# A change to a kernel

A Trainium2 kernel in raw Bass. Each change is traced through the code before it is run; then its result is given, and at the end why.

## The inputs

From the reference program:

~~~python
D_MODEL = 1024
BATCH = 1
SEQ = 512
DEPTH = 2
DEC_BATCH = 8
DEC_SEQ = 4
PAST_LEN = 4096
PAGE_SIZE = 128
MIX_WIDTH = D_MODEL
H_GLA = 4
DV_GLA = (MIX_WIDTH // 2) // H_GLA
DK_GLA = DV_GLA // 2
GATE_RANK = 16
GATE_TEMP = 16.0
H_RET = 4
DK_RET = (MIX_WIDTH // 2) // H_RET
DV_RET = DK_RET
D_FF = ((8 * D_MODEL // 3 + 127) // 128) * 128
CHUNK = 64
ROPE_BASE = 10000.0
EPS = 1e-6
PROJ_SIZES = (H_GLA * DK_GLA, H_GLA * DK_GLA, H_GLA * DV_GLA, H_GLA * DV_GLA, GATE_RANK,
              H_RET * DK_RET, H_RET * DK_RET, H_RET * DV_RET, H_RET * DV_RET)
PROJ_COLS = sum(PROJ_SIZES)
kernel_name = "hymba_gla_retnet_macaron_step"
_drawn_inputs = setup_inputs
def setup_inputs(seed: int = 0) -> dict:
    key = jax.random.key(seed)
    ks = jax.random.split(key, 16)
    f = jnp.float32
    nrm = lambda k, shape, s: jax.random.normal(k, shape, f) * s
    return {
        "x_prompt": nrm(ks[0], (BATCH, SEQ, D_MODEL), 1.0),
        "x_sample": nrm(ks[1], (DEC_BATCH, DEC_SEQ, D_MODEL), 1.0),
        "state_gla": nrm(ks[2], (DEPTH, DEC_BATCH, H_GLA, DK_GLA, DV_GLA), 2.0),
        "state_ret": nrm(ks[3], (DEPTH, DEC_BATCH, H_RET, DK_RET, DV_RET), 2.0),
        "norm_g": 1.0 + nrm(ks[4], (DEPTH, 6, D_MODEL), 0.05),
        "w1_gu": nrm(ks[5], (DEPTH, D_MODEL, 2 * D_FF), D_MODEL ** -0.5),
        "w1_down": nrm(ks[6], (DEPTH, D_FF, D_MODEL), D_FF ** -0.5),
        "w2_gu": nrm(ks[7], (DEPTH, D_MODEL, 2 * D_FF), D_MODEL ** -0.5),
        "w2_down": nrm(ks[8], (DEPTH, D_FF, D_MODEL), D_FF ** -0.5),
        "w_in": nrm(ks[9], (DEPTH, D_MODEL, PROJ_COLS), D_MODEL ** -0.5),
        "w_a2": nrm(ks[10], (DEPTH, GATE_RANK, H_GLA * DK_GLA), GATE_RANK ** -0.5),
        "b_a": nrm(ks[11], (DEPTH, H_GLA * DK_GLA), 0.1),
        "gn_gla": 1.0 + nrm(ks[12], (DEPTH, H_GLA * DV_GLA), 0.05),
        "gn_ret": 1.0 + nrm(ks[13], (DEPTH, H_RET * DV_RET), 0.05),
        "w_out": nrm(ks[14], (DEPTH, MIX_WIDTH, D_MODEL), MIX_WIDTH ** -0.5),
    }
def setup_inputs(seed=0):
    import zlib
    import numpy as np
    out = dict(_drawn_inputs(seed))
    spreads = {}
    factors = {}
    for name, (base, spread) in spreads.items():
        noise = np.random.default_rng([zlib.crc32(name.encode()), seed]).standard_normal(out[name].shape)
        drawn = base * np.exp(spread * noise) if base else spread * noise
        out[name] = __import__('jax').numpy.asarray(drawn.astype(out[name].dtype))
    for name, factor in factors.items():
        out[name] = (out[name] * factor).astype(out[name].dtype)
    return out
~~~

## The kernel

This version passes the check below. Parts that the changes do not touch are left out, as marked.

~~~python
from contextlib import ExitStack
import concourse.bass as bass
from concourse import mybir
F32 = mybir.dt.float32
F32R = mybir.dt.float32r
U8 = mybir.dt.uint8
ALU = mybir.AluOpType
ACT = mybir.ActivationFunctionType
AX = mybir.AxisListType
P = 128
EPS = 1e-6
LN_EXP = "natural_log_exp_and_others"
GATE_TEMP = 16.0
SPLIT_SLOTS = 4
UNITS = 4
UNIT_KT = 8
# ... lines 17 to 21 left out
        self.sem, self.per = sem, per_layer
# ... lines 23 to 32 left out
def trunk_kernel(nc, x_prompt, x_sample, state_gla, state_ret, norm_g, w1_gu, w1_down, w2_gu, w2_down,
                 w_in, w_a2, b_a, gn_gla, gn_ret, w_out, consts, masks,
                 y_prompt, y_sample, gla_p, ret_p, gla_s, ret_s, gammas):
    DEPTH, NS, HG, DKG, DV = state_gla.shape
# ... lines 37 to 39 left out
    TS = NS * DS
    T = TP + TS
    HALF = T // 2
    TA = 2 * CH
    TOK = (slice(0, TA), slice(TA, T))
    KD = D // P
    KP = KD // 2
    FF = w1_down.shape[1]
    KF = FF // P
    GR = w_a2.shape[1]
    NCH = TP // CH
    HA = HG + HR
    QT = HG * DKG // P
    NN = norm_g.shape[1]
    DOWN_KT = [(KF + UNITS - 1 - u) // UNITS for u in range(UNITS)]
    FULL_KT = [KD] * UNITS
    HELD_UNITS = (0, 1, 2)
    HELD = sum(DOWN_KT[u] for u in HELD_UNITS)
    cc, _ = const_layout(HR, T, TS, NS)
# ... lines 59 to 69 left out
    IN_GROUPS = (("qk_a", 0), ("q_r", RET_Q), ("k_r", RET_K), ("v_a", GLA_V), ("v_r", RET_V),
                 ("g_a", GLA_G), ("g_r", RET_G))
    NIN = 1 + UNITS * len(IN_GROUPS)
    UP_GROUPS, DOWN_GROUPS, OUT_GROUPS = KF // 2, KD, KD // UNITS
    UP = (0, UP_GROUPS + DOWN_GROUPS + len(IN_GROUPS) + OUT_GROUPS)
    DOWN = (UP[0] + UP_GROUPS, UP[1] + UP_GROUPS)
    WIN = DOWN[0] + DOWN_GROUPS
    WOUT = WIN + len(IN_GROUPS)
    GROUPS = DOWN[1] + DOWN_GROUPS
# ... lines 79 to 88 left out
    ROT0 = 1 + UNITS
    V_LAST = 5 * UNITS
    G0 = V_LAST + 1
    S = NCH
    QUADS = P // TS
    KR, KG = HR * P, QT * P
    IN_ORDER = (1, 2, 3, 0) + tuple(range(4, NIN))
    IN_BANK = [6, 0, 2, 4] + [2 * (t % 2) for t in range(4, NIN)]
# ... lines 97 to 103 stand in the diff
    BACK_S_AT = 6
    DELTAS_BEHIND = {1: (0, 1), 2: (2, 3), 3: (4,), 4: (5, 6), 5: (7,)}
    UPDATE_ORDER = tuple(range(HG, HA)) + tuple(range(HG))
    with ExitStack() as ctx:
# ... lines 108 to 111 left out
        def sig(name, per_layer):
            return Signal(sem(name), per_layer)
        def overlay(*tensors):
            out = []
            with ExitStack() as place:
                for name, shape, dt in tensors:
                    out.append(place.enter_context(nc.sbuf_tensor(name, shape, dt)))
            return out
        x = sb("x", [P, KD, T])
        raw = sb("raw", [P, UNITS, UNIT_KT, P])
        w_hi = sb("w_hi", [P, SPLIT_SLOTS, UNIT_KT // 2, P], F32R)
        w_lo = sb("w_lo", [P, SPLIT_SLOTS, UNIT_KT // 2, P], F32R)
# ... lines 124 to 134 left out
        xs_hi, xs_lo = overlay(("xs_hi", [P, KD, T], F32R), ("xs_lo", [P, KD, T], F32R))
        y, = overlay(("y", [P, KD, T], F32))
        _, held = overlay(("ahead_of_held", [P, KD * T], F32), ("held", [P, HELD, 2, P], F32R))
        ret_state, gla_state, v_gla_s, v_split, k_split = overlay(
# ... lines 139 to 141 left out
        _, v_spread, k_spread = overlay(
# ... lines 143 to 145 left out
        h_hi, h_lo = overlay(("h_hi", [P, KF, T], F32R), ("h_lo", [P, KF, T], F32R))
        x_tok, vec_rows, mask_rows = overlay(("x_tok", [P, NCH + 1, D], F32), ("vec_rows", [P, P], F32),
                                             ("mask_rows", [P, masks.shape[1]], F32))
        y_tok, = overlay(("y_tok", [P, NCH + 1, D], F32))
        (qk_a, b_cum, e_buf, k_lvl, _, q_dec, k_dec, v_t, g_t, q_r, k_r, a_gla, a_gla_s, a_ret_s,
         w_a2_sb) = overlay(
            ("qk_a", [P, 2 * QT, T], F32), ("b_cum", [P, QT, T], F32), ("e_buf", [P, QT, T], F32),
            ("k_lvl", [P, QT, T], F32), ("spare", [P, QT, HALF], F32),
# ... lines 154 to 161 left out
        v_tok, k_tok, a_ret, s_ret, o_tok, rms, v_ret_s = overlay(
# ... lines 163 to 167 left out
        v_rows, = overlay(("v_rows", [P, 2, HA, P], F32R))
        _, y_out, o_lo, o_hi = overlay(("ahead_of_v_t", [P, 7 * QT * T + QT * HALF], F32), ("y_out", [P, KD, T], F32),
                                       ("o_lo", [P, HA, T], F32R), ("o_hi", [P, HA, T], F32R))
        assert KD == HA == 2 * HR
        _, x_sq = overlay(("ahead_of_g_t", [P, (7 * QT + HA) * T + QT * HALF], F32), ("x_sq", [P, KD, T], F32))
# ... lines 173 to 178 stand in the diff
        q_ret_s = v_tok[:, 0].rearrange("p h v -> p (h v)")[:, 0:HR * QW].rearrange("p (h t) -> p h t", t=QW)
        def v_by_batch(i):
            return v_rows[:, (i + 1) % 2].rearrange("p h v -> p (h v)")[:, 0:NS * DV].rearrange("p (b v) -> p b v", b=NS)
        ps = ctx.enter_context(nc.psum_tensor("ps", [P, 8, 512], F32))
# ... lines 183 to 191 left out
        def c(name, parts=P):
            a, b = cc[name]
            return cst[0:parts, a:b]
# ... lines 195 to 203 left out
        raw_ready = [sem(f"raw_ready{i}") for i in range(UNITS)]
# ... lines 205 to 207 left out
        split_used = [sem(f"split_used{i}") for i in range(SPLIT_SLOTS)]
        x_turned = sem("x_turned")
        s_zeroed = sem("s_zeroed")
        w_a2_loaded, a_loaded = sem("w_a2_loaded"), sem("a_loaded")
# ... lines 212 to 218 stand in the diff
        y_sq, y_read = sig("y_sq", 3 * KD + 4), sig("y_read", 3 * KD + 4)
        acc_step = sig("acc_step", 3 * (KD - 2))
        post_sum, post_log, post_ready = sig("post_sum", 3 * 2), sig("post_log", 3 * 2), sig("post_ready", 3 * 2)
        x_ready = sig("x_ready", 3 * 2 * KP)
        y_scaled = sig("y_scaled", 3 * 2 * KP)
        gate_scaled, up_scaled = sig("gate_scaled", 2 * KF), sig("up_scaled", 2 * KF)
        gate_silu, h_prod = sig("gate_silu", 2 * KF), sig("h_prod", 2 * KF)
        hh_ready, h_ready = sig("hh_ready", 2 * KF), sig("h_ready", 2 * KF)
        in_read = sig("in_read", NIN)
        z_ready, z_abs, z_min = sig("z_ready", 1), sig("z_abs", 1), sig("z_min", 1)
        z_exp, z_ln, log_gate, b_ready = sig("z_exp", 1), sig("z_ln", 1), sig("log_gate", 1), sig("b_ready", 1)
        swapped, rot_parts, rotated = sig("swapped", 2 * HR), sig("rot_parts", 2 * HR), sig("rotated", 2 * HR)
        silu_done = sig("silu_done", HA)
        diff_ready, exp_ready, prod_ready = sig("diff_ready", NL + 1), sig("exp_ready", NL + 2), sig("prod_ready", NL + 2)
        diag_prod = sig("diag_prod", 1)
        scores_ready, scores_taken, a_zeroed = sig("scores_ready", NL + 2), sig("scores_taken", NL + 2), sig("a_zeroed", 1)
        NSTEP = NCH + 1
        turned, v_tok_ready, k_tok_ready = sig("turned", NSTEP + 1), sig("v_tok_ready", NCH), sig("k_tok_ready", NCH)
        qd_ready, q_zeroed, q_masked = sig("qd_ready", NCH - 1), sig("q_zeroed", 1), sig("q_masked", 1)
        ret_scores, a_ret_ready = sig("ret_scores", NSTEP), sig("a_ret_ready", NSTEP)
        state_delta, state_ready = sig("state_delta", NCH), sig("state_ready", NCH)
        o_ready, o_sq, o_ms = sig("o_ready", NSTEP), sig("o_sq", NSTEP), sig("o_ms", NSTEP)
        o_log, o_root, o_normed = sig("o_log", NSTEP), sig("o_root", NSTEP), sig("o_normed", NSTEP)
        o_turned, o_gated = sig("o_turned", NSTEP), sig("o_gated", NSTEP - 1)
        first_copied, first_gated = sig("first_copied", 1), sig("first_gated", 1)
        rows_spread = sig("rows_spread", 1)
        k_decayed, k_high, k_low = sig("k_decayed", 1), sig("k_high", 1), sig("k_low", 1)
        v_high, v_low = sig("v_high", 2), sig("v_low", 2)
        v_masked, s_delta, s_updated = sig("v_masked", HA), sig("s_delta", HA), sig("s_updated", HA)
        states_stored, states_loaded = sem("states_stored"), sem("states_loaded")
        oh_ready, ol_ready = sig("oh_ready", 3 * HA), sig("ol_ready", 3 * HA)
# ... lines 250 to 257 left out
        def wait(eng, signal, l, i):
            eng.wait_ge(signal.sem, signal.at(l, i))
        def split_slot(u, half):
            return 2 * (u % 2) + half
        def half_units(kt):
            return (0, 0, (kt + 1) // 2), (1, (kt + 1) // 2, kt // 2)
        UNIT_ORDER = tuple((u, half) for u in range(UNITS) for half in range(2))
        PAIR_ORDER = ((0, 0), (1, 0), (0, 1), (1, 1)) + UNIT_ORDER[4:]
        def wait_unit(eng, g, u):
            eng.wait_ge(split_used[split_slot(u, 1)], 2 * g + (u // 2 + 2))
        def wait_in_tile(eng, l, t):
            wait_unit(eng, l * GROUPS + (WIN + (t - 1) // UNITS), (t - 1) % UNITS)
# ... lines 270 to 274 left out
        STATS_BEHIND = {(l, q): (l, q - 1) if q else (l - 1, 2) for l in range(DEPTH) for q in range(3) if l or q}
        def wait_x(eng, l, q, a, k):
            if l == 0 and q == 0:
# ... lines 278 to 286 stand in the diff
            s = split_slot(u, half)
            return w_hi[:, s, 0:n, :], w_lo[:, s, 0:n, :]
        def ahead_of_wait(eng):
# ... lines 290 to 297 left out
        def _(sp):
# ... lines 299 to 303 left out
            def unit(g, u, rows, kt):
                sp.wait_ge(split_ready[split_slot(u, 1)], 2 * g + (u // 2 + 1))
                sp.sem_inc(units_issued, 1)
                sp.dma_start(raw[:, u, 0:kt, :], rows.rearrange("(k p) m -> p k m", p=P)).then_inc(raw_ready[u], 16)
            def k_parts(g, w, l, cols, kts):
                k0 = 0
                for u in range(UNITS):
                    unit(g, u, w[l, k0 * P:(k0 + kts[u]) * P, cols], kts[u])
                    k0 += kts[u]
            def ffn(l, f, w_gu, w_down):
                with sp.Fori(0, UP_GROUPS) as i:
                    for u in range(UNITS):
                        unit(l * GROUPS + UP[f] + i, u, w_gu[l, :, bass.ds(i * (2 * P) + (u // 2 * P + u % 2 * FF), P)], KD)
                with sp.Fori(0, DOWN_GROUPS) as m:
                    k_parts(l * GROUPS + DOWN[f] + m, w_down, l, bass.ds(m * P, P), DOWN_KT)
            with sp.Fori(0, DEPTH) as l:
                ffn(l, 0, w1_gu, w1_down)
                for j, (_, col) in enumerate(IN_GROUPS):
                    for u in range(UNITS):
                        unit(l * GROUPS + (WIN + j), u, w_in[l, :, col + u * P:col + (u + 1) * P], KD)
                for j in range(OUT_GROUPS):
                    for u in range(UNITS):
                        unit(l * GROUPS + (WOUT + j), u, w_out[l, :, j * (UNITS * P) + u * P:j * (UNITS * P) + (u + 1) * P], KD)
# ... lines 327 to 345 left out
            sp.wait_ge(stored, 4 * 16)
        @block.gpsimd
        def _(pool):
# ... lines 349 to 358 stand in the diff
            def spread_sample(l):
                wait(pool, in_read, l, NIN - 1)
                for n, src, dst in ((HA, v_t, v_spread), (HR, k_r, k_spread[:, 0:HR, :]), (QT, k_dec, k_spread[:, HR:HR + QT, :])):
# ... lines 362 to 364 left out
            def mask_queries(l):
                pool.wait_ge(tables_loaded, 16)
                wait(pool, o_ready, l, NCH - 2)
                pool.sem_inc(mask_begun, 1)
# ... lines 369 to 378 left out
                            src[:, :, t0:t0 + nb * DS].rearrange("p h (b t) -> p h b t", b=nb),
                            scale.broadcast_to([P, n, nb, DS]), ALU.mult)
# ... lines 381 to 387 stand in the diff
                        group(l * GROUPS + DOWN[f] + i, DOWN_KT)
                    group(l * GROUPS + DOWN[f] + KD - 1, DOWN_KT, keep=HELD_UNITS)
                    if f == 0:
# ... lines 391 to 403 stand in the diff
                pe.sem_inc(split_used[s], 1)
            def wait_split(g, u, half):
                pe.wait_ge(split_ready[split_slot(u, half)], 2 * g + (u // 2 + 3))
            def products(wh, wl, hi, lo, kx, bank, start, stop, parts=(0, 1)):
                for n, (w, v) in enumerate(((wh, hi), (wh, lo), (wl, hi))):
                    for a in parts:
                        mm = pe.matmul(bank_part(bank, a), w, v[:, kx, TOK[a]], start=(start and n == 0),
                                       stop=(stop and n == 2))
                return mm
            def unit(g, u, kt, hi, lo, k0, bank, first, last, before_k=None, halves=(0, 1)):
                for half, h0, n in half_units(kt):
                    if half not in halves:
                        continue
                    s = split_slot(u, half)
                    wait_split(g, u, half)
                    for k in range(n):
                        if before_k:
                            before_k(k0 + h0 + k)
                        mm = products(w_hi[:, s, k, :], w_lo[:, s, k, :], hi, lo, k0 + h0 + k, bank, first and h0 + k == 0, last and h0 + k == kt - 1)
                    mm.then_inc(split_used[s], 1)
            def keep_clock_up(n, bank):
                for _ in range(n):
                    pe.matmul(ps[:, bank, 0:2 * P], ones, cst[:, 0:2 * P], start=True, stop=True)
            def pre_stats(l, q):
                wait(pe, xsq_step, l, q * KP + KP - 1)
                for cols, place in STATS_PLACE:
                    mm = pe.matmul(place, ones, x_sq[:, 0, cols], start=True, stop=True)
                mm.then_inc(pre_sum.sem, 1)
            def up_chunk(g, par):
                for j in range(2):
                    unit(g, 2 * par + j, KD, xs_hi, xs_lo, 0, 4 * par + 2 * j, True, True)
            def first_three(l, q, g0):
                for a in range(2):
                    for half, k0, n in half_units(KD):
                        if a == 0:
# ... lines 439 to 444 stand in the diff
                                mm = products(w_hi[:, s, k, :], w_lo[:, s, k, :], xs_hi, xs_lo, k0 + k, 2 * j,
# ... lines 446 to 453 stand in the diff
                        for k in range(n):
                            mm = products(w_third[:, k0 + k, 0, :], w_third[:, k0 + k, 1, :], xs_hi, xs_lo, k0 + k, 4,
                                          k0 + k == 0, k0 + k == KD - 1, parts=(a,))
                        if a == 1:
                            mm.then_inc(split_used[split_slot(2, half)], 1)
            def ffn(l, f):
                g0 = l * GROUPS + UP[f]
                if f == 1:
                    wait(pe, s_updated, l, HA - 1)
# ... lines 463 to 471 stand in the diff
                        up_chunk(g0 + i, par)
                wait(pe, up_scaled, l, f * KF + KF - 2)
                def down_tile(m, par, before_k=None):
                    k0 = 0
                    for u in range(UNITS):
                        unit(l * GROUPS + DOWN[f] + m, u, DOWN_KT[u], h_hi, h_lo, k0, 2 * par, u == 0, u == UNITS - 1,
                             before_k=before_k)
                        k0 += DOWN_KT[u]
                down_tile(0, 0, before_k=lambda k: wait(pe, h_ready, l, f * KF + k))
                down_tile(1, 1)
                with pe.Fori(1, DOWN_GROUPS // 2 - 1) as i:
                    for par in range(2):
                        pe.wait_ge(y_read.sem, l * y_read.per + i * 2 + (Y_AT[2 * f] + par - 1))
                        down_tile(i * 2 + par, par)
                wait(pe, y_read, l, Y_AT[2 * f] + KD - 4)
                down_tile(KD - 2, 0)
                wait(pe, y_read, l, Y_AT[2 * f] + KD - 3)
                last_down_tile(l, f)
            def last_down_tile(l, f):
                g = l * GROUPS + DOWN[f] + KD - 1
                starts = [sum(DOWN_KT[:u]) for u in range(UNITS)]
                for a, order in ((0, (0, 1, 2, 3)), (1, (3, 0, 1, 2))):
                    for u in order:
                        for half, h0, n in half_units(DOWN_KT[u]):
                            s = split_slot(u, half)
                            if a == 0:
                                wait_split(g, u, half)
                            wh, wl = weight_place(u, half, h0, n, u in HELD_UNITS)
                            for k in range(n):
                                kx = starts[u] + h0 + k
                                mm = products(wh[:, k, :], wl[:, k, :], h_hi, h_lo, kx, 2, u == order[0] and h0 + k == 0,
                                              u == order[-1] and h0 + k == DOWN_KT[u] - 1, parts=(a,))
                                if k == n - 1 and a == (0 if u in HELD_UNITS else 1):
                                    mm.then_inc(split_used[s], 1)
                        if a == 1 and u in HELD_UNITS:
                            mm.then_inc(held_used.sem, 1)
                        if a == 1 and u == order[0]:
                            post_stats(l, 2 * f, 0)
                    if a == 0:
                        mm.then_inc(part_done.sem, 1)
            def post_stats(l, q, a):
                wait(pe, acc_step, l, q * (KD - 2) + KD - 3)
                pe.matmul(bank_part(4, a), ones, acc[:, TOK[a]], start=True, stop=False)
                wait(pe, y_sq, l, Y_AT[q] + KD - 1 + (a if q != 1 else 2 * a))
                if q == 1 and a == 1:
                    pe.matmul(bank_part(4, a), ones, sq[:, (KD - 2) % 2, TOK[a]], start=False, stop=False)
                pe.matmul(bank_part(4, a), ones, sq[:, (KD - 1) % 2, TOK[a]], start=False, stop=True)\
                    .then_inc(post_sum.sem, 1)
            def in_tile(l, t, halves=(0, 1)):
                j, u = (t - 1) // UNITS, (t - 1) % UNITS
                if t >= 4 and 0 in halves:
                    wait(pe, in_read, l, t - 2 if t >= 6 else t - 4)
                unit(l * GROUPS + (WIN + j), u, KD, xs_hi, xs_lo, 0, IN_BANK[t], True, True, halves=halves)
# ... lines 525 to 531 stand in the diff
                            mm = pe.matmul(bank_part(IN_BANK[0], a)[0:2 * GR], a_w[:, k, :], v[:, k, TOK[a]],
                                           start=(k == 0 and n == 0), stop=(k == KD - 1 and n == 1))
                mm.then_inc(a_done.sem, 1)
# ... lines 535 to 542 left out
            def level_scores(l, n):
# ... lines 544 to 557 left out
                if m < DS:
                    wait(pe, scores_taken, l, n - 1)
                    pe.sem_inc(sample_begun, 1)
                    for hh in range(QT):
                        for p in range(2):
                            rows = slice(p * DKG, (p + 1) * DKG)
                            mm = pe.matmul(ps[0:TS, 4 + 2 * ((n + 1) % 2) + p, hh * TS // 2:(hh + 1) * TS // 2],
                                           k_lvl[rows, hh, TP:T], q_lvl[rows, hh, TP // 2:HALF], start=True, stop=True)
                mm.then_inc(scores_ready.sem, 1)
            def diagonal_scores(l, sample):
                wait(pe, diag_prod, l, 0)
                wait(pe, scores_taken, l, NL if sample else NL - 1)
                pe.sem_inc(sample_begun, 1)
# ... lines 571 to 597 left out
            def turn_sample(l, part):
                b0 = BANK0[S]
                if part == 0:
# ... lines 601 to 604 left out
                for h in range(HG):
                    pe.transpose(ps[:, b0 + part, h * P:(h + 1) * P], v_spread[:, part * HG + h, :], ident)
                for i in range(QT if part else HR):
                    mm = pe.transpose(ps[:, b0 + 2 + part, i * P:(i + 1) * P], k_spread[:, part * HR + i, :], ident)
# ... lines 609 to 671 left out
            def out_sample(l, heads):
                if heads[0] == 0:
                    wait(pe, q_masked, l, 0)
                    pe.wait_ge(states_loaded, l * STATE_LOADS + STATE_LOADS)
                    pe.sem_inc(sample_begun, 1)
# ... lines 677 to 737 left out
            def first_out_pair(l):
                g = l * GROUPS + WOUT
                for half, k0, n in half_units(KD):
                    for j in range(2):
                        wait_split(g, j, half)
                    for k in range(n):
                        if k0 + k == BACK_S_AT:
                            back(l, S)
                        wait(pe, ol_ready, l, k0 + k)
                        for j in range(2):
                            s = split_slot(j, half)
                            products(w_hi[:, s, k, :], w_lo[:, s, k, :], o_hi, o_lo, k0 + k, 4 + 2 * j, k0 + k == 0,
                                     k0 + k == KD - 1, parts=(0,))
                for j in range(2):
                    for half, k0, n in half_units(KD):
                        s = split_slot(j, half)
                        for k in range(n):
                            wait(pe, ol_ready, l, 2 * HA + k0 + k)
                            mm = products(w_hi[:, s, k, :], w_lo[:, s, k, :], o_hi, o_lo, k0 + k, 4 + 2 * j, k0 + k == 0,
                                          k0 + k == KD - 1, parts=(1,))
                        mm.then_inc(split_used[s], 1)
            def out_projection(l):
                first_out_pair(l)
                for m in range(1, KD - 2):
                    if m > 1:
                        wait(pe, y_read, l, Y_AT[1] + m - 2)
                        unit(l * GROUPS + (WOUT + m // UNITS), m % UNITS, KD, o_hi, o_lo, 0, 4 + 2 * (m % 2), True, True)
                    for i in DELTAS_BEHIND[m]:
# ... lines 766 to 801 stand in the diff
                mm = pe.transpose(ps[:, 4, d * TS:(d + 1) * TS], x_tok[0:TS, NCH, d * P:(d + 1) * P], ident[0:TS, 0:TS])
            mm.then_inc(x_turned, 1)
            for d in range(KD):
# ... lines 805 to 813 left out
            for l in range(DEPTH):
                ffn(l, 0)
                first_three(l, 1, l * GROUPS + WIN)
                gate_tile(l)
                for t in range(UNITS, NIN - 2):
                    in_tile(l, t)
                    if t == UNITS:
# ... lines 821 to 839 left out
            post_stats(DEPTH - 1, 2, 1)
            for a in range(2):
                if a:
                    wait(pe, post_log, DEPTH - 1, 5)
                else:
                    wait(pe, y_read, DEPTH - 1, Y_AT[2] + KD)
# ... lines 846 to 857 left out
        def _(act):
            def pre_high(l, q, a, k):
                wait_x(act, l, q, a, k)
                act.activation(xs_hi[:, k, TOK[a]], x[:, k, TOK[a]], ACT.Copy, scale=gain(l, 2 * q, k))\
# ... lines 862 to 865 left out
                act.activation(dst, src, ACT.Ln, bias=eps, scale=1.0 / D).then_inc(log_sig.sem, 1)
                wait(act, log_sig, l, i)
                act.activation(dst, dst, ACT.Exp, scale=-0.5).then_inc(ready_sig.sem, 1)
# ... lines 869 to 882 stand in the diff
                    split_high(l * GROUPS + (WIN + (t - 1) // UNITS), (t - 1) % UNITS, FULL_KT)
                else:
                    split_high(l * GROUPS + WOUT, t - NIN, FULL_KT)
            def first_group(l, q):
                return l * GROUPS + (UP[0], WIN, UP[1])[q]
            def pre_norm(l, q, first=0):
                g = first_group(l, q)
                for k in range(first, KD):
                    pre_high(l, q, 0, k)
                    if l == 0 and q == 0 and 1 <= k <= 4:
                        split_high(g, (k - 1) % 2, FULL_KT, ((k - 1) // 2,))
                if l == 0 and q == 0:
                    act.dma_start(cst[:, cc["cos"][0]:], consts[:, cc["cos"][0]:]).then_inc(tables_loaded, 16)
# ... lines 896 to 902 stand in the diff
                        pre_square(l, q, k // 2)
                split_high(g, 3, FULL_KT)
                if q != 1:
                    split_high(g + 1, 0, FULL_KT)
# ... lines 907 to 918 left out
            def up_pair(l, f, i, next_kts, units=((0, 1), (2, 3))):
                for par in range(2):
# ... lines 921 to 925 left out
                    for u in units[par]:
                        split_high(l * GROUPS + UP[f] + i + 1, u, next_kts)
            def up(l, f):
                act.preload_act_table(ACT.Silu)
                up_pair(l, f, 0, FULL_KT, units=((1,), (2, 3)))
                with act.Fori(1, UP_GROUPS - 1) as i:
                    up_pair(l, f, i, FULL_KT)
                up_pair(l, f, UP_GROUPS - 1, DOWN_KT)
            def first_units(l, q, units):
                if q == 2 and l == DEPTH - 1:
                    return
                g = first_group(l + q // 2, (q + 1) % 3)
                for u, half in units:
                    split_high(g, u, FULL_KT, (half,))
            def split_before(l, q, g0, m):
                if q != 1:
# ... lines 942 to 957 stand in the diff
                    wait(act, acc_step, l, q * (KD - 2) + max(m - 2, 1) - 1)
                act.activation(sq[:, m % 2, cols], tile, ACT.Square).then_inc(y_sq.sem, 1)
                act.activation(y_buf(q)[:, m, cols], tile, ACT.Copy, scale=post_gain(l, q, m))\
                    .then_inc(y_read.sem, 1)
            def post_norm(l, q, g0, last_unit, after_tile=None):
# ... lines 963 to 967 left out
                for m in range(KD - 1 if q != 1 else KD - 2):
                    split_before(l, q, g0, m)
                    wait_unit(act, *last_unit(g0, m))
                    evict(l, q, m)
                    split_behind(l, q, g0, m)
                    if after_tile:
                        after_tile(l, m)
                if q == 1:
                    first_units(l, q, UNIT_ORDER[0:2])
# ... lines 977 to 994 stand in the diff
                evict(l, q, KD - 1, TOK[0])
                first_units(l, q, UNIT_ORDER[2:4])
# ... lines 997 to 1005 left out
            down_unit = lambda g0, m: (g0 + m, UNITS - 1)
            out_unit = lambda g0, m: (g0 + m // UNITS, m % UNITS)
# ... lines 1008 to 1048 left out
            def take_sample(l, part):
                wait(act, turned, l, S + part)
                bank = ps[:, BANK0[S] + part, :].rearrange("p (h v) -> p h v", v=DV)
                act.activation((v_gla_s, v_ret_s)[part][:, :, :], bank[0:TS], ACT.Copy)
                act.activation(v_split[:, HG * part:HG * part + HG, :], bank, ACT.Copy).then_inc(v_high.sem, 1)
# ... lines 1054 to 1065 left out
            def high_outputs(l, part):
                if part == 0:
                    wait(act, first_gated, l, 0)
                wait(act, o_gated, l, (0, NCH - 2, S - 1)[part])
                for h in range(HA):
                    act.activation(o_hi[:, h, CONV[part]], v_t[:, h, CONV[part]], ACT.Copy, scale=head_gain(l, h))\
                        .then_inc(oh_ready.sem, 1)
            def store_behind(l, m):
                for i in DELTAS_BEHIND.get(m - 1, ()):
# ... lines 1075 to 1099 left out
            for l in range(DEPTH):
                pre_norm(l, 0, 4 if l else 0)
                up(l, 0)
                post_norm(l, 0, l * GROUPS + DOWN[0], down_unit)
                pre_norm(l, 1, 4)
                for t in range(UNITS + 1, SCAN_SLOT + 2):
# ... lines 1106 to 1115 left out
                for t in range(SCAN_SLOT, NIN):
# ... lines 1117 to 1139 left out
                    if t in IN_SLOT_STEPS:
                        kind, c_ = IN_SLOT_STEPS[t]
                        for part in HALF_STEPS.get(kind, (kind,)):
                            act_step(l, part, c_)
# ... lines 1144 to 1159 left out
                post_norm(l, 1, l * GROUPS + WOUT, out_unit, after_tile=store_behind)
                pre_norm(l, 2, AHEAD_OF_6)
                up(l, 1)
                post_norm(l, 2, l * GROUPS + DOWN[1], down_unit)
# ... lines 1164 to 1172 left out
        def _(dve):
            def pre_low(l, q, a, k):
                wait(dve, xh_ready, l, (2 * q + a) * KD + k)
                dve.scalar_tensor_tensor(out=xs_lo[:, k, TOK[a]], in0=x[:, k, TOK[a]], scalar=gain(l, 2 * q, k),
                                         in1=xs_hi[:, k, TOK[a]].bitcast(F32), op0=ALU.mult, op1=ALU.subtract)\
                   .then_inc(xs_ready.sem, 1)
            def add_x_squares(l, q):
                for n, (to, frm, size, ready, step) in enumerate(((0, 2, 2, 1, None), (4, 6, 2, 3, None), (0, 4, 2, None, 1),
                                                                  (0, 1, 1, None, 2))):
                    if ready is not None:
                        wait(dve, xsq_ready, l, q * KP + ready)
                    if step is not None:
# ... lines 1185 to 1187 left out
            def up(l, f):
                with dve.Fori(0, UP_GROUPS) as i:
                    for par in range(2):
                        at = l * gate_scaled.per + i * 2 + (f * KF + par + 1)
                        wait(dve, pre_ready, l, 2 * f)
                        wait_unit(dve, l * GROUPS + UP[f] + i, 2 * par + 1)
# ... lines 1194 to 1205 left out
            def add_squares(l, q, m):
                if m == 0 or m == KD - 1:
                    return
                wait(dve, y_sq, l, Y_AT[q] + m)
# ... lines 1210 to 1214 left out
            def residual(l, q, pre=None):
# ... lines 1216 to 1218 left out
                for a in range(2):
# ... lines 1220 to 1229 left out
                    for j in (0, 2):
# ... lines 1231 to 1234 left out
                        if pre is not None:
# ... lines 1236 to 1239 left out
                if pre is not None:
                    add_x_squares(*pre)
            def take_tile(l, t):
# ... lines 1243 to 1250 left out
                kind, i = IN_GROUPS[(t - 1) // UNITS][0], (t - 1) % UNITS
                out = {"qk_a": qk_a, "v_a": v_t, "q_r": q_r, "k_r": k_r, "v_r": v_t, "g_a": g_t, "g_r": g_t}[kind]
                i += {"v_r": HG, "g_r": HG}.get(kind, 0)
# ... lines 1254 to 1284 left out
            def products(l, s):
                queries, keys = qk_a[:, 0:QT, :], qk_a[:, QT:2 * QT, :]
                j = STEPS.index(s)
                wait(dve, exp_ready, l, j)
                if s == "q":
                    dve.tensor_copy(chunk_decay[:, :, 0:NCH], e_buf[:, :, CH - 1:TP:CH])
                    dve.tensor_copy(chunk_decay[:, :, NCH:NCH + NS], e_buf[:, :, TP + DS - 1:T:DS])
                    dve.tensor_tensor(q_dec[:, :, :], queries, e_buf[:, :, :], ALU.mult).then_inc(prod_ready.sem, 1)
                elif s == "k":
                    dve.tensor_tensor(k_dec[:, :, :], keys, e_buf[:, :, :], ALU.mult).then_inc(prod_ready.sem, 1)
                else:
                    m = LEVELS[s]
                    w = T if m < DS else TP
                    if s:
                        wait(dve, scores_ready, l, s - 1)
                    else:
                        wait(dve, a_zeroed, l, 0)
                    dve.tensor_tensor(k_lvl[:, :, 0:w], keys[:, :, 0:w], e_buf[:, :, 0:w], ALU.mult)
                    dve.tensor_tensor(q_lvl[:, :, 0:w // 2].rearrange("p q (n m) -> p q n m", m=m),
                                      by_block(queries, w, m)[:, :, :, 1, :],
                                      by_block(e_buf, w, m)[:, :, :, 1, :], ALU.mult).then_inc(prod_ready.sem, 1)
# ... lines 1306 to 1346 left out
            def low_values(l, part):
                wait(dve, v_high, l, part)
                low, heads = slice(P // 2, P), slice(HG * part, HG * part + HG)
                dve.tensor_tensor(v_split[low, heads, :], ps[low, BANK0[S] + part, :].rearrange("p (h v) -> p h v", v=DV),
# ... lines 1351 to 1433 left out
            def low_outputs(l, part):
                for h in range(HA):
                    wait(dve, oh_ready, l, part * HA + h)
                    dve.scalar_tensor_tensor(out=o_lo[:, h, CONV[part]], in0=v_t[:, h, CONV[part]], scalar=head_gain(l, h),
                                             in1=o_hi[:, h, CONV[part]].bitcast(F32), op0=ALU.mult, op1=ALU.subtract)\
# ... lines 1439 to 1498 left out
            for l in range(DEPTH):
# ... lines 1500 to 1503 left out
                for t in IN_ORDER:
# ... lines 1505 to 1516 left out
                    if t == UNITS:
# ... lines 1518 to 1535 left out
                    if t in PROD_SLOT:
                        products(l, PROD_SLOT[t])
# ... lines 1538 to 1543 left out
                    if t in IN_SLOT_STEPS:
                        kind, c_ = IN_SLOT_STEPS[t]
                        for part in HALF_STEPS.get(kind, (kind,)):
# ... lines 1547 to 1597 left out
def _tables(np, HR, DKR, TP, NS, DS):
    TS = NS * DS
    T = TP + TS
    cols, n = const_layout(HR, T, TS, NS)
    tab = np.zeros((P, n), np.float32)
    def put(name, a):
        lo, hi = cols[name]
# ... lines 1605 to 1607 left out
    half = DKR // 2
# ... lines 1609 to 1624 left out
    keep = np.ones((P, T))
# ... lines 1626 to 1630 left out
    parts = []
# ... lines 1632 to 1634 left out
    parts.append(np.eye(CH, dtype=bool))
    return tab, np.concatenate(parts, 1).astype(np.float32), [float(g) for g in gam]
def kernel(**inputs):
# ... lines 1638 to 1644 left out
    DEPTH, NS, HG, DKG, DV = given["state_gla"].shape
# ... lines 1646 to 1659 left out
~~~

## The check

Each version is built for the chip and then run in the instruction-level simulator with its race detector on. The run must end, and the outputs must be finite and agree with the reference within bounds. A version can fail by a data race, a semaphore race, a deadlock, NaN or inf, wrong values, a read of memory that it has not written, or a refusal by the build. The simulator fills memory that was never written with NaN and refuses most reads of bytes that still belong to an earlier tile.

## Change 1, to the kernel above

~~~diff
--- before.py
+++ after.py
@@ -97,7 +97,8 @@
     IN_SLOT_STEPS = {23: ("turn", 0), 24: ("scores", 0), 25: ("out", 0), 26: ("turn", 1)}
     HALF_STEPS = {"out": ("squares", "root"), "scores": ("scores", "state")}
     TURN_BANKS = (7, 4, 5)
-    WARM_UP, AHEAD_OF_6 = 7, 2
+    WARM_UP, AHEAD_OF_6 = 7, 4
+    STATS_AT, SUMS_AT = (2, 2, 2), 3
     assert NCH == 4
     BANK0 = (4, 4, 0, 4, 0)
     BACK_BANKS = ((2, 3), (5, 7), (1, 3), (5, 7), (1, 3))
@@ -173,6 +174,8 @@
         _, q_lvl = overlay(("ahead_of_g_t2", [P, (7 * QT + HA) * T + QT * HALF], F32), ("q_lvl", [P, QT, HALF], F32))
         _, w_third = overlay(("ahead_of_a_gla", [P, (7 * QT + 2 * HA + 2 * HR) * T + QT * HALF], F32),
                              ("w_third", [P, UNIT_KT, 2, P], F32R))
+        _, w_fourth = overlay(("ahead_of_fourth", [P, 7 * QT * T + QT * HALF - 2 * UNIT_KT * P], F32),
+                              ("w_fourth", [P, UNIT_KT, 2, P], F32R))
         sb("h_place", [P, 2 * KF * T])
         QW = NS * TS
         q_gla_s = acc[:, 0:QT * QW].rearrange("p (q t) -> p q t", t=QW)
@@ -212,7 +215,7 @@
         a_high, a_split, a_done = sig("a_high", 1), sig("a_split", 1), sig("a_done", 1)
         xh_ready, xs_ready = sig("xh_ready", 3 * 2 * KD), sig("xs_ready", 3 * 2 * KD)
         xsq_ready, xsq_step, pre_sum = sig("xsq_ready", 3 * KP), sig("xsq_step", 3 * KP), sig("pre_sum", 3)
-        out_part_done = sig("out_part_done", 3)
+        out_part_done = sig("out_part_done", 4)
         part_done, held_used = sig("part_done", 2), sig("held_used", 2 * len(HELD_UNITS))
         pre_log, pre_ready = sig("pre_log", 3), sig("pre_ready", 3)
         Y_AT = (0, KD + 1, 2 * KD + 3)
@@ -278,9 +281,10 @@
                 eng.wait_ge(x_ready.sem, k + 2)
             else:
                 eng.wait_ge(x_ready.sem, X0 + (l * 3 + q - 1) * 2 * KP + a * KP + k // 2 + 1)
-        def weight_place(u, half, k0, n, keep, third=False):
-            if third:
-                return w_third[:, k0:k0 + n, 0, :], w_third[:, k0:k0 + n, 1, :]
+        THIRD_OWN, LAST_OWN = {2: w_third}, {2: w_third, 3: w_fourth}
+        def weight_place(u, half, k0, n, keep, own=None):
+            if own is not None:
+                return own[:, k0:k0 + n, 0, :], own[:, k0:k0 + n, 1, :]
             if keep:
                 at = sum(DOWN_KT[:u]) + k0
                 return held[:, at:at + n, 0, :], held[:, at:at + n, 1, :]
@@ -349,10 +353,10 @@
             for s in range(SPLIT_SLOTS):
                 pool.sem_inc(split_ready[s], 2)
             pool.wait_ge(loaded, LOADS)
-            def group(g, kts, order=UNIT_ORDER, keep=(), first=False):
+            def group(g, kts, order=UNIT_ORDER, keep=(), own={}):
                 for i, (u, half) in enumerate(order):
                     _, k0, n = half_units(kts[u])[half]
-                    hi, lo = weight_place(u, half, k0, n, u in keep, first and u == 2)
+                    hi, lo = weight_place(u, half, k0, n, u in keep, own.get(u))
                     pool.wait_ge(hi_split, g * (2 * UNITS) + (i + 1))
                     pool.tensor_tensor(lo, raw[:, u, k0:k0 + n, :], hi.bitcast(F32), ALU.subtract)\
                         .then_inc(split_ready[split_slot(u, half)], 1)
@@ -381,7 +385,7 @@
                 o.then_inc(q_masked.sem, 1)
             for l in range(DEPTH):
                 for f in range(2):
-                    group(l * GROUPS + UP[f], FULL_KT, UNIT_ORDER if l or f else PAIR_ORDER, first=True)
+                    group(l * GROUPS + UP[f], FULL_KT, UNIT_ORDER if l or f else PAIR_ORDER, own=THIRD_OWN)
                     with pool.Fori(1, UP_GROUPS) as i:
                         group(l * GROUPS + UP[f] + i, FULL_KT)
                     with pool.Fori(0, DOWN_GROUPS - 1) as i:
@@ -391,13 +395,13 @@
                         wait(pool, a_high, l, 0)
                         pool.tensor_tensor(a_w[:, :, GR:2 * GR], a_raw[:, :, :], a_w[:, :, 0:GR].bitcast(F32),
                                            ALU.subtract).then_inc(a_split.sem, 1)
-                        group(l * GROUPS + WIN, FULL_KT, first=True)
+                        group(l * GROUPS + WIN, FULL_KT, own=THIRD_OWN)
                         with pool.Fori(1, len(IN_GROUPS)) as i:
                             group(l * GROUPS + WIN + i, FULL_KT)
                         spread_sample(l)
                         mask_queries(l)
                         group(l * GROUPS + WOUT, FULL_KT)
-                        group(l * GROUPS + WOUT + 1, FULL_KT, first=True)
+                        group(l * GROUPS + WOUT + 1, FULL_KT, own=LAST_OWN)
         @block.tensor
         def _(pe):
             for s in range(SPLIT_SLOTS):
@@ -439,6 +443,8 @@
                             for j in range(2):
                                 wait_split(g0, j, half)
                         for k in range(n):
+                            if a == 0 and k0 + k == STATS_AT[q] and (l, q) in STATS_BEHIND:
+                                post_stats(*STATS_BEHIND[l, q], 1)
                             wait(pe, xs_ready, l, (q * 2 + a) * KD + k0 + k)
                             for j in range(2):
                                 s = split_slot(j, half)
@@ -446,8 +452,6 @@
                                               k0 + k == 0, k0 + k == KD - 1, parts=(a,))
                                 if a == 1 and k == n - 1:
                                     mm.then_inc(split_used[s], 1)
-                            if a == 0 and k0 + k == (3 if q == 2 else 1) and (l, q) in STATS_BEHIND:
-                                post_stats(*STATS_BEHIND[l, q], 1)
                     for half, k0, n in half_units(KD):
                         if a == 0:
                             wait_split(g0, 2, half)
@@ -463,9 +467,8 @@
                 elif l == 0:
                     keep_clock_up(WARM_UP, 6)
                 first_three(l, 2 * f, g0)
-                unit(g0, 3, KD, xs_hi, xs_lo, 0, 6, True, True, halves=(0,))
-                pre_stats(l, 2 * f)
-                unit(g0, 3, KD, xs_hi, xs_lo, 0, 6, True, True, halves=(1,))
+                unit(g0, 3, KD, xs_hi, xs_lo, 0, 6, True, True,
+                     before_k=lambda k: pre_stats(l, 2 * f) if k == SUMS_AT else None)
                 with pe.Fori(1, UP_GROUPS) as i:
                     for par in range(2):
                         pe.wait_ge(up_scaled.sem, l * up_scaled.per + i * 2 + (f * KF + par - 1))
@@ -525,7 +528,7 @@
             def gate_tile(l):
                 wait(pe, a_split, l, 0)
                 for k in range(KD):
-                    if k == KD // 2:
+                    if k == SUMS_AT:
                         pre_stats(l, 1)
                     for n, v in enumerate((xs_hi, xs_lo)):
                         for a in range(2):
@@ -766,36 +769,34 @@
                         sample_delta(l, i)
                 last_out_tiles(l)
             def last_out_tiles(l):
-                g, u6, u7 = l * GROUPS + (WOUT + OUT_GROUPS - 1), UNITS - 2, UNITS - 1
-                for half in range(2):
-                    pe.sem_inc(split_used[split_slot(u6, half)], 1)
-                def part_6(a):
-                    for half, k0, n in half_units(KD):
-                        if a == 0:
-                            wait_split(g, u6, half)
-                        for k in range(k0, k0 + n):
-                            mm = products(w_third[:, k, 0, :], w_third[:, k, 1, :], o_hi, o_lo, k, 4, k == 0, k == KD - 1,
-                                          parts=(a,))
-                    mm.then_inc(out_part_done.sem, 1)
+                g = l * GROUPS + (WOUT + OUT_GROUPS - 1)
+                def slots_free(u):
+                    for half in range(2):
+                        pe.sem_inc(split_used[split_slot(u, half)], 1)
+                def part(u, a, half):
+                    _, k0, n = half_units(KD)[half]
+                    if a == 0:
+                        wait_split(g, u, half)
+                    w = LAST_OWN[u]
+                    for k in range(k0, k0 + n):
+                        mm = products(w[:, k, 0, :], w[:, k, 1, :], o_hi, o_lo, k, 4 + 2 * (u % 2), k == 0, k == KD - 1,
+                                      parts=(a,))
+                    if half == 1:
+                        mm.then_inc(out_part_done.sem, 1)
                 wait(pe, y_read, l, Y_AT[1] + KD - 4)
-                part_6(0)
+                slots_free(2)
+                part(2, 0, 0)
+                part(2, 0, 1)
                 wait(pe, y_read, l, Y_AT[1] + KD - 3)
-                for a in range(2):
-                    for half, k0, n in half_units(KD):
-                        s = split_slot(u7, half)
-                        if a == 0:
-                            wait_split(g, u7, half)
-                        for k in range(n):
-                            mm = products(w_hi[:, s, k, :], w_lo[:, s, k, :], o_hi, o_lo, k0 + k, 6, k0 + k == 0,
-                                          k0 + k == KD - 1, parts=(a,))
-                        if a == 1:
-                            mm.then_inc(split_used[s], 1)
-                            if half == 0:
-                                wait(pe, y_read, l, Y_AT[1] + KD - 2)
-                                post_stats(l, 1, 0)
-                    if a == 0:
-                        mm.then_inc(out_part_done.sem, 1)
-                part_6(1)
+                slots_free(3)
+                part(3, 0, 0)
+                part(3, 0, 1)
+                part(3, 1, 0)
+                wait(pe, y_read, l, Y_AT[1] + KD - 2)
+                post_stats(l, 1, 0)
+                part(3, 1, 1)
+                part(2, 1, 0)
+                part(2, 1, 1)
             pe.wait_ge(loaded, LOADS)
             pe.transpose(ps[:, 5, 0:NV], vec_rows[0:NV, :], ident[0:NV, 0:NV]).then_inc(vec_turned, 1)
             for d in range(KD):
@@ -869,14 +870,14 @@
             def post_root(l, q, a):
                 wait(act, post_sum, l, 2 * q + a)
                 root(acc[:, TOK[a]], bank_part(4, a), 2 * q + a, post_log, post_ready, l)
-            def split_high(g, u, kts, halves_of=(0, 1), keep=False, third=False):
+            def split_high(g, u, kts, halves_of=(0, 1), keep=False, own=None):
                 for half in halves_of:
                     if half == 0:
                         act.wait_ge(raw_ready[u], g * 16 + 16)
                     _, k0, n = half_units(kts[u])[half]
-                    if not keep and not third:
+                    if not keep and own is None:
                         act.wait_ge(split_used[split_slot(u, half)], 2 * g + (u // 2 + 1))
-                    hi, _ = weight_place(u, half, k0, n, keep, third)
+                    hi, _ = weight_place(u, half, k0, n, keep, own)
                     act.activation(hi, raw[:, u, k0:k0 + n, :], ACT.Copy).then_inc(hi_split, 1)
             def split_in(l, t):
                 if t < NIN:
@@ -896,7 +897,8 @@
                     act.dma_start(mask_rows[:, :], masks).then_inc(masks_loaded, 16)
                 if (l, q) in STATS_BEHIND:
                     post_root(*STATS_BEHIND[l, q], 1)
-                split_high(g, 2, FULL_KT, third=True)
+                if q != 2:
+                    split_high(g, 2, FULL_KT, own=w_third)
                 for k in range(KD):
                     pre_high(l, q, 1, k)
                     if k % 2:
@@ -942,16 +944,16 @@
                     split_high(g0 + m + 1, 0, DOWN_KT, keep=(m + 2 == KD))
                     split_high(g0 + m + 1, 1, DOWN_KT, (0,), keep=(m + 2 == KD))
                 elif m + 2 == KD - 1:
-                    split_high(g0 + (m + 2) // UNITS, (m + 2) % UNITS, FULL_KT, (0,))
+                    split_high(g0 + (m + 2) // UNITS, (m + 2) % UNITS, FULL_KT, (0,), own=w_fourth)
             def split_behind(l, q, g0, m):
                 if q != 1:
                     split_high(g0 + m + 1, 1, DOWN_KT, (1,), keep=(m + 2 == KD))
                     split_high(g0 + m + 1, 2, DOWN_KT, keep=(m + 2 == KD))
                     split_high(g0 + m + 1, 3, DOWN_KT)
                 elif m + 2 < KD - 1:
-                    split_high(g0 + (m + 2) // UNITS, (m + 2) % UNITS, FULL_KT, third=(m + 2 == KD - 2))
+                    split_high(g0 + (m + 2) // UNITS, (m + 2) % UNITS, FULL_KT, own=w_third if m + 2 == KD - 2 else None)
                 elif m + 2 < KD:
-                    split_high(g0 + (m + 2) // UNITS, (m + 2) % UNITS, FULL_KT, (1,))
+                    split_high(g0 + (m + 2) // UNITS, (m + 2) % UNITS, FULL_KT, (1,), own=w_fourth)
             def evict(l, q, m, cols=slice(0, T)):
                 tile = pair((2 if q == 1 else 0) + m % 2)[:, cols]
                 if m >= 2:
@@ -977,18 +979,18 @@
                     wait(act, out_part_done, l, 0)
                     evict(l, q, KD - 2, TOK[0])
                     after_tile(l, KD - 2)
+                    first_units(l, q, UNIT_ORDER[2:4])
                     wait(act, out_part_done, l, 1)
                     evict(l, q, KD - 1, TOK[0])
                     post_root(l, q, 0)
-                    first_units(l, q, UNIT_ORDER[2:3])
-                    wait_unit(act, *last_unit(g0, KD - 1))
+                    wait(act, out_part_done, l, 2)
                     evict(l, q, KD - 1, TOK[1])
-                    first_units(l, q, UNIT_ORDER[3:4])
                     act.wait_ge(states_stored, l * STATE_DMAS + STATE_DMAS)
                     for k in range(AHEAD_OF_6):
                         pre_high(l, 2, 0, k)
-                    wait(act, out_part_done, l, 2)
+                    wait(act, out_part_done, l, 3)
                     evict(l, q, KD - 2, TOK[1])
+                    split_high(first_group(l, 2), 2, FULL_KT, own=w_third)
                     return
                 first_units(l, q, UNIT_ORDER[0:2])
                 wait(act, part_done, l, q // 2)
~~~

### Trace

1. Diff in order.
 - `AHEAD_OF_6` goes 2 → 4; `STATS_AT` and `SUMS_AT` are new.
 - `w_fourth` overlays the `h_place` area.
 - `out_part_done` goes 3 → 4 per layer.
 - `weight_place`, Pool `group` and `split_high` take `own` instead of `third`/`first`.
 - `post_stats` in `first_three` moves to before the `xs_ready` wait of k=2 for every q.
 - `pre_stats` moves to k=3 (fourth unit and gate tile).
 - `last_out_tiles` is rewritten: unit 3 runs from `w_fourth`, with `slots_free`.
 - ACT: unit 2 of q=2 is split at the end of `post_norm(l,1)`, unit 1 is split earlier, and tile 7 part 1 waits on `out_part_done`.

2. Sizes: QT=2, T=544, HALF=272, KD=8, TA=256. `w_fourth` starts at float 7·1088+544−2048 = 6112 and ends at 8160, where `v_t` and `y_out` start. It covers `k_dec` (7072–8160) and most of `q_dec` (5984–7072). `h_place` is 2·22·544 = 23936 floats, so it fits. Both the ACT copy and the Pool subtract write SBUF, which is legal.

3. Is `q_dec` or `k_dec` still needed when `w_fourth` is written? The first write is `split_before` at m=5, after ACT passed `wait_unit` for tile 4. PE finished tile 4 after `first_out_pair`, which needed `ol_ready` for all tokens, hence `q_masked` and the sample outputs. The transposes of `k_spread` precede that on PE. Later writers of floats 6112–8160 are `h_hi` tiles 11–14 of ffn 1, which follow matmuls issued after `part(3,1,1)`. Closed on the printed lines.

4. Slot counts. With g = WOUT+1, tile 4 is unit 0 (slots 0,1) and tile 5 is unit 1 (slots 2,3). `slots_free(2)` comes after `y_read` KD−4, which is tile 4's eviction. `slots_free(3)` comes after KD−3, which is tile 5's. Each slot thus gets its second increment of the group only after the real use ended, although a bare `sem_inc` orders only dispatch. `first_units(UNIT_ORDER[0:2])` follows the eviction of tile 5, so both waits are met. `UNIT_ORDER[2:4]` needs `slots_free(3)`, which needs only tile 5's eviction. No cycle.

5. Order of `hi_split`. ACT issues tile 6 at m=4, tile 7's halves at m=5, then units 0 and 1 of group UP[1], then unit 2 at the end of `post_norm`, then unit 3 in `pre_norm`. Pool walks the same `UNIT_ORDER`. Counts agree.

6. `out_part_done`: `part(2,0,1)` makes 1, `part(3,0,1)` 2, `part(3,1,1)` 3, `part(2,1,1)` 4. ACT waits indices 0, 1, 2, 3 for tile 6a, 7a, 7b, 6b. Unit 2 of q=2 overwrites `w_third` after index 3, so PE has finished reading it. Agrees.

7. `xs_hi` tiles 2 and 3 are now written ahead too. That comes after `wait_ge(states_stored, ...)`, as for tiles 0 and 1. `pre_norm(l, 2, AHEAD_OF_6)` starts at 4, so no tile is skipped or doubled. The x waits for k=0..3 need x pairs 0 and 1 of part 0, which the residual can produce after `post_root(l, q, 0)`.

8. The moved `post_stats(l,1,1)` in `first_three(l,2,...)`. Banks: tile 6 is at `4 + 2 * (u % 2)` = 4, so `part(2,1,*)` writes `bank_part(4, 1)`. ACT reads that place in `evict(l, q, KD - 2, TOK[1])`, by a Square (increments `y_sq`) and then a Copy (increments `y_read`). `post_stats(l,1,1)` writes the same `bank_part(4, 1)`: `pe.matmul(bank_part(4, a), ones, acc[:, TOK[a]], start=True, stop=False)`. Question: what makes that write wait for the eviction?

9. Inside `post_stats` the wait before this first matmul is `acc_step` index KD−3 only. The `y_sq` wait comes after it. Does `acc_step` KD−3 imply 6b was evicted? It cannot: `post_stats(l,1,0)` waits for the same count, and ACT reaches the eviction of 6b only after `post_root(l, q, 0)`, which waits on that `post_sum`. The separate matmul on `sq[:, (KD - 2) % 2, TOK[a]]` for q=1, a=1 also shows that `acc` lacks 6b.

10. PE waits before it, in order after `part(2,1,1)`:
 - `s_updated` from the state update;
 - `wait_split(g0, j, 0)` for units 0 and 1, split by ACT before 6b;
 - `xs_ready` for k=0 and k=1.

 The wait on unit 2, which ACT splits after 6b, stands later in `first_three`.

11. ACT order around it: `pre_high(l,2,0,k)` for k=0,1,2,3, then `wait(out_part_done, 3)`, then evict 6b. `xs_ready` for k=0,1 needs `pre_high` 0 and 1 and `pre_low` 0 and 1. All of these can complete while ACT still runs `pre_high` 2 and 3.

12. Before the change, `AHEAD_OF_6` was 2 and `post_stats` stood after the products of k=3. PE had then waited for `xs_ready` k=2 and 3, whose `pre_high` came behind the eviction of 6b on ACT, a strict FIFO engine. That was the ordering edge. Both alterations remove it: k=2,3 moved ahead of 6b, and PE waits only through k=1.

13. Could the hidden residual lines restore it? ACT needs x pairs 0 and 1 before evicting 6b, so those pairs cannot depend on 6b. `pre_low` 0 and 1 need only them and `xh_ready` on the printed lines. The left-out residual lines are not shown in full, and no printed line there names the 6b eviction.

14. Effect: a TensorE write with start into bank 5 is unordered with a ScalarE read of the same columns. The Trainium skill's PSUM page states that two engines on one bank and quadrant at once raise a collision, so such access must be guarded by semaphore. The old tile 6 part 1 can also be lost.

15. Other uses of `STATS_AT`: for q=0 and q=1 the last tile is 7 in pair 1 (banks 2,3), so bank 5 is free. The old place after k=1 is the same point as before k=2. Moving `pre_stats` to k=3 only needs `xsq_step`, which does not depend on the tiles being computed.

16. Forecast: overlays, slot counts and split order close. The unguarded write of `bank_part(4, 1)` against the eviction of tile 6 part 1 does not, and it arises in every layer. The detector should report it as a data race before any value comparison.

Verdict before the run: it fails with a data race (chance of passing: 6 in 100).

### Result

The version failed with a data race.

~~~text
PsumBankConflict: PSUM bank conflict (core 0): Activation READ(ps) and the earlier PE WRITE(ps) both use PSUM bank 5, partitions 0-31, and nothing orders them: the earlier instruction is PE instruction #5439 and engine Activation is only synchronized with PE instructions through #5426.
Prior Instruction I-5210 :  PE Matmult wait:S[acc_step]>=12 out=[dt.float32@ps_set+2560:[[4096, 128], [1, 288]]] in=[dt.float32@acc_set+256:[[544, 128], [1, 288]], dt.float32@cst_set+128:[[3057, 128], [1, 128]]] start_tensor_calc=True stop_tensor_calc=False tile_size=(128, 128) tile_position=(0, 0) 
Current Instruction I-12600 : ACT Activation wait:S[acc_step]>=10 out=[dt.float32@sq_set+256:[[1088, 128], [1, 288]]] in=[dt.float32@ps_set+2560:[[4096, 128], [1, 288]], 0, 1, 0] func=ActivationFunctionType.Square  update:S[y_sq]++1
~~~

## Trying a fix

Steps 8 to 13 found it: PE #5439 (I-5210, `acc_step` >= 12) is the `start=True` matmul of `post_stats(0, 1, 1)`; I-12600 (`acc_step` >= 10) is the Square of tile 6b. ACT knows PE only through #5426. The repair waits for the Copy's `y_read`; `y_sq` comes too early.

~~~diff
--- before.py
+++ after.py
@@ -515,4 +515,6 @@
             def post_stats(l, q, a):
                 wait(pe, acc_step, l, q * (KD - 2) + KD - 3)
+                if q == 1 and a == 1:
+                    wait(pe, y_read, l, Y_AT[q] + KD + 1)
                 pe.matmul(bank_part(4, a), ones, acc[:, TOK[a]], start=True, stop=False)
                 wait(pe, y_sq, l, Y_AT[q] + KD - 1 + (a if q != 1 else 2 * a))
~~~

Projection 1 has ten evictions: tiles 0 to 5, 6a, 7a, 7b, 6b. Index `Y_AT[1] + KD + 1` is therefore the Copy of 6b, the last reader of bank 5. ACT reaches it without `post_stats(l, 1, 1)`, so no cycle shows on printed lines. The left-out residual lines and the new `w_fourth` overlay remain as risks: a second race may have been hidden. They weigh less than the direct edge. Chance of passing: 82 in 100.

The patched version passed the check.

The pass confirms that both reads of tile 6 part 1 now precede the write, so the patch cures the fault and keeps every line of the change; the patched version was not run on a chip. For q=2, PE now waits before the products of k=2 until that eviction ends. Setting `STATS_AT[2]` to 5 would also order it, through `xs_ready` for k=4, but would give up the early place for q=2; that variant was not run.

## Why change 1 failed

The deciding rule, in the message and in the Trainium skill's PSUM page, is that two engines on one bank and quadrant must be ordered. Before the change, `xs_ready` for k=2 and 3 gave that order by way of ACT's queue. By that page an overlap on a chip raises `PSUM_COLLISION` and corrupts reads. A `start=True` write that came before the eviction would also replace part 1 of tile 6.

The trace in hindsight. Steps 8 to 12 decided it, and they hold.

Step 14 took `bank_part(4, 1)` of step 8 to be bank 5, though the definition of `bank_part` is left out; the message's bank 5 confirms it. Step 13 rested on left-out residual lines; the reported lack of order settles it.

The patched version, which keeps every edit of the change, passed, so the closures on `w_fourth`, slot counts and split order stand for the simulator. Step 14's lost tile data was not shown by a run.

To carry over. When work is moved ahead of a PSUM eviction on one engine, or a matmul is moved earlier on PE, check whether a wait on later work had been the only order between that matmul's bank and the eviction, and whether the waits before its first write still imply the last read.
